# A change to a kernel

A Trainium2 kernel in raw Bass. Each change is traced through the code before it is run; then its result is given, and at the end why.

## The inputs

From the reference program:

~~~python
D_MODEL = 1024
BATCH = 1
SEQ = 1024
DEPTH = 1
DEC_BATCH = 8
DEC_SEQ = 8
PAST_LEN = 512
PAGE_SIZE = 128
DIFF_HEADS = 8
DIFF_HEAD_DIM = 64
DIFF_V_DIM = 2 * DIFF_HEAD_DIM
ROT_DIM = DIFF_HEAD_DIM // 4
ROPE_THETA = 500000.0
Q_BLOCK = 128
RET_HEADS = 4
RET_KEY_DIM = 256
RET_VALUE_DIM = 512
RET_THETA = 10000.0
RET_CHUNK = 128
FFN_HIDDEN = ((8 * D_MODEL // 3 + 255) // 256) * 256
NORM_EPS = 1e-5
NEG_INF = -1e30
DIFF_QK_W = DIFF_HEADS * 2 * DIFF_HEAD_DIM
DIFF_V_W = DIFF_HEADS * DIFF_V_DIM
RET_QK_W = RET_HEADS * RET_KEY_DIM
RET_V_W = RET_HEADS * RET_VALUE_DIM
IN_WIDTHS = (DIFF_QK_W, DIFF_QK_W, DIFF_V_W, RET_QK_W, RET_QK_W, RET_V_W, RET_V_W, D_MODEL, D_MODEL)
IN_W = sum(IN_WIDTHS)
kernel_name = "hybrid_diffattn_retention_decode_step"
F32 = jnp.float32
_drawn_inputs = setup_inputs
def setup_inputs(seed: int = 0) -> dict:
    key = jax.random.key(seed)
    ks = jax.random.split(key, 24)
    n_pages = PAST_LEN // PAGE_SIZE
    n_used = DEC_BATCH * n_pages
    n_phys = n_used + n_used // 4
    page_table = jax.random.permutation(ks[0], n_phys)[:n_used].reshape(DEC_BATCH, n_pages).astype(jnp.int32)
    def nrm(k, shape, scale):
        return scale * jax.random.normal(k, shape, F32)
    return {
        "x_prompt": nrm(ks[1], (BATCH, SEQ, D_MODEL), 1.0),
        "x_sample": nrm(ks[2], (DEC_BATCH, DEC_SEQ, D_MODEL), 1.0),
        "cache_k": nrm(ks[3], (DEPTH, n_phys, PAGE_SIZE, DIFF_HEADS, 2, DIFF_HEAD_DIM), 1.0),
        "cache_v": nrm(ks[4], (DEPTH, n_phys, PAGE_SIZE, DIFF_HEADS, DIFF_V_DIM), 1.0),
        "state_ret": nrm(ks[5], (DEPTH, DEC_BATCH, RET_HEADS, RET_KEY_DIM, RET_VALUE_DIM), 0.5),
        "page_table": page_table,
        "norm_mix_g": 1.0 + nrm(ks[6], (DEPTH, D_MODEL), 0.02),
        "w_in": nrm(ks[7], (DEPTH, D_MODEL, IN_W), D_MODEL ** -0.5),
        "b_gate": nrm(ks[8], (DEPTH, 2 * D_MODEL), 0.02),
        "lambda_q1": nrm(ks[9], (DEPTH, DIFF_HEAD_DIM), 0.1),
        "lambda_k1": nrm(ks[10], (DEPTH, DIFF_HEAD_DIM), 0.1),
        "lambda_q2": nrm(ks[11], (DEPTH, DIFF_HEAD_DIM), 0.1),
        "lambda_k2": nrm(ks[12], (DEPTH, DIFF_HEAD_DIM), 0.1),
        "subln_g": 1.0 + nrm(ks[13], (DEPTH, DIFF_V_DIM), 0.02),
        "w_pa": nrm(ks[14], (DEPTH, DIFF_V_W, D_MODEL), DIFF_V_W ** -0.5),
        "w_pb": nrm(ks[15], (DEPTH, RET_V_W, D_MODEL), RET_V_W ** -0.5),
        "w_o": nrm(ks[16], (DEPTH, D_MODEL, D_MODEL), D_MODEL ** -0.5),
        "norm_ffn_g": 1.0 + nrm(ks[17], (DEPTH, D_MODEL), 0.02),
        "w_gu": nrm(ks[18], (DEPTH, D_MODEL, 2 * FFN_HIDDEN), D_MODEL ** -0.5),
        "w_down": nrm(ks[19], (DEPTH, FFN_HIDDEN, D_MODEL), FFN_HIDDEN ** -0.5),
        "norm_final_g": 1.0 + nrm(ks[20], (D_MODEL,), 0.02),
    }
def setup_inputs(seed=0):
    import zlib
    import numpy as np
    out = dict(_drawn_inputs(seed))
    spreads = {}
    factors = {'b_gate': 8.0,
     'lambda_q1': 8.0,
     'lambda_k1': 8.0,
     'subln_g': 6.538,
     'norm_ffn_g': 4.284,
     'norm_final_g': 2.957}
    for name, (base, spread) in spreads.items():
        noise = np.random.default_rng([zlib.crc32(name.encode()), seed]).standard_normal(out[name].shape)
        drawn = base * np.exp(spread * noise) if base else spread * noise
        out[name] = __import__('jax').numpy.asarray(drawn.astype(out[name].dtype))
    for name, factor in factors.items():
        out[name] = (out[name] * factor).astype(out[name].dtype)
    return out
~~~

## The kernel

This version passes the check below. Parts that the changes do not touch are left out, as marked.

~~~python
import math
from contextlib import ExitStack
import numpy as np
import concourse.bass as bass
from concourse import mybir
F = mybir.dt.float32
R = mybir.dt.float32r
I32 = mybir.dt.int32
BF = mybir.dt.bfloat16
ALU = mybir.AluOpType
ACT = mybir.ActivationFunctionType
AX = mybir.AxisListType
D = 1024
TP = 1024
DB, DS = 8, 8
TS = DB * DS
T = TP + TS
NT = TP // 128 + 1
SAMPLE = NT - 1
KD = D // 128
# ... lines 21 to 23 left out
DH, DHD, DV = 8, 64, 128
# ... lines 25 to 28 left out
NEG = -1e30
EPS = 1e-5
LAM_INIT = 0.8 - 0.6 * math.exp(-0.3 * 0)
WN = 512
N_TM = 14
N_FM = 8
N_GU = FFN // 256
DOWN_K = [8, 8, 6]
CHUNKS = [(0, 384), (384, 384), (768, 320)]
RING = 6
# ... lines 39 to 41 left out
W_TM, W_FM = 0, N_TM
W_PA = W_FM + N_FM
W_PB = W_PA + 2
W_O = W_PB + 4
W_GU = W_O + 2
W_DN = W_GU + N_GU
N_W = W_DN + 2 * len(DOWN_K)
W_NK = [KD] * W_DN + [k for k in DOWN_K for _ in range(2)]
# ... lines 50 to 59 left out
    return sum(len(OPERANDS[plain(m)]) for m in range(n)) + (OPERANDS[plain(n)].index(name) if name else 0)
def v_step(n, name):
    return sum(len(V_STEPS[plain(m)]) for m in range(n)) + V_STEPS[plain(n)].index(name) + 1
# ... lines 63 to 68 stand in the diff
    return TS if t == SAMPLE else 128
def banks_before(w):
    n = 0
    for v in range(w):
        if v == W_GU:
            n += 2 * NT
        n += 0 if W_GU <= v < W_DN else NT if v < W_FM or W_O <= v < W_GU or v >= W_DN else 12
    return n + (2 * NT if w == W_GU else 0)
class Count:
# ... lines 78 to 85 left out
    def value(self):
        return self.n if self.i is None else self.i * self.per + self.n
# ... lines 88 to 92 left out
def hybrid_layer(nc, x_prompt, x_sample, cache_k, cache_v, state_ret, page_table, norm_mix_g, w_in, b_gate,
                 lambda_q1, lambda_k1, lambda_q2, lambda_k2, subln_g, w_pa, w_pb, w_o, norm_ffn_g, w_gu,
                 w_down, norm_final_g, c_ident, c_rope_diff, c_rope_ret, c_causal, c_comb,
# ... lines 96 to 98 left out
    sb = lambda name, shape, dt=F, st=ctx: st.enter_context(nc.sbuf_tensor(name, shape, dt))
# ... lines 100 to 105 left out
    ident = sb("ident", [128, 128])
    gain = sb("gain", [128, T])
    rope_diff = sb("rope_diff", [128, NT, 2, 16])
    stage = [sb(f"stage{h}", [128, KD // 2, WN]) for h in range(2)]
    w_h = [sb(f"w_h{s}", [128, KD, WN], R) for s in range(2)]
    w_l = [sb(f"w_l{s}", [128, KD, WN], R) for s in range(2)]
    edge = sb("edge", [128, 3328])
    bias = sb("bias", [128, 16])
    ss = sb("ss", [128, NT])
    rstd = sb("rstd", [128, NT])
    newton = sb("newton", [128, NT])
    ones = sb("ones", [128, 1])
# ... lines 118 to 136 left out
    xt_h1, xt_l1, xs_hl1, acc1 = activations(1, st)
    st.close()
    st = ExitStack()
    xt_h2, xt_l2, xs_hl2, acc2 = activations(2, st)
    st.close()
    x_rows = acc1[:, :].rearrange("p (t d) -> p t d", d=D)
# ... lines 143 to 145 left out
    stage_loaded = [sem("stage_loaded0"), sem("stage_loaded1")]
    ones_set = sem("ones_set")
# ... lines 148 to 150 left out
    w_high = sem("w_high")
    w_split = sem("w_split")
    bank_full = sem("bank_full")
    mix_full, mix_free = sem("mix_full"), sem("mix_free")
    bank_free = sem("bank_free")
    x_loaded = [sem(f"x_loaded{i}") for i in range(3)]
    const_loaded = sem("const_loaded")
    ident_loaded = sem("ident_loaded")
    gain_loaded = sem("gain_loaded")
    dve_step = sem("dve_step")
    norm_sems = {n: {k: sem(f"{k}_{n}") for k in ("squares", "variance", "deviation", "scaled", "high")
                     if (n, k) != ("final", "high")} for n in ("mix", "ffn", "final")}
# ... lines 163 to 170 left out
    def w_source(w):
        if w < W_PA:
            return w_in[0].rearrange("(k p) n -> p k n", p=128)[:, :, w * WN:(w + 1) * WN]
        if w < W_PB:
            return w_pa[0].rearrange("(k p) n -> p k n", p=128)[:, :, (w - W_PA) * WN:(w - W_PA + 1) * WN]
        if w < W_O:
            half, n = divmod(w - W_PB, 2)
            return w_pb[0].rearrange("(k p) n -> p k n", p=128)[:, half * KD:(half + 1) * KD, n * WN:(n + 1) * WN]
        if w < W_GU:
            return w_o[0].rearrange("(k p) n -> p k n", p=128)[:, :, (w - W_O) * WN:(w - W_O + 1) * WN]
        chunk, n = divmod(w - W_DN, 2)
        k0 = sum(DOWN_K[:chunk])
        return w_down[0].rearrange("(k p) n -> p k n", p=128)[:, k0:k0 + DOWN_K[chunk], n * WN:(n + 1) * WN]
    def load_half(sp, src, h, nk=KD):
        lo, hi = 4 * h, min(4 * h + 4, nk)
        mid = (lo + hi) // 2
        for a, b in ((lo, mid), (mid, hi)):
            sp.dma_start(stage[h][:, a - lo:b - lo, :], src[:, a:b, :]).then_inc(stage_loaded[h], 16)
    def load_w_half(sp, w, h):
# ... lines 190 to 196 stand in the diff
            load_w_half(sp, w, h)
    def load_w_in(sp, i, w):
# ... lines 199 to 209 stand in the diff
        for h in range(2):
            for u in range(2):
                sp.dma_start(stage[h][:, :, 256 * u + 128 * (n % 2):256 * u + 128 * (n % 2) + 128],
                             src[:, 4 * h:4 * h + 4, u * FFN + n * 128:u * FFN + (n + 1) * 128]).then_inc(
                                 stage_loaded[n % 2], 16)
    def gpsimd_program(pool):
        def split(w, s, nk=KD, used=None, beat=None, done=None, no=None, loaded=None):
            if used is not None:
                pool.wait_ge(bank_full, used)
            if done is not None:
                pool.wait_ge(op_done, done)
            no, loaded = (w, w * 32) if no is None else (no, loaded)
            for h in range(2):
                lo, hi = 4 * h, min(4 * h + 4, nk)
                pairs = [(k, k + 1) for k in range(lo, hi)]
                pool.wait_ge(stage_loaded[h], loaded + 32)
                for a, b in pairs:
                    src = stage[h][:, a - lo:b - lo, :]
                    if beat is not None:
                        pool.wait_ge(mix_ready, beat + (8 * h + a - lo) * 13 // 16 + 1)
# ... lines 230 to 236 stand in the diff
                    last = nc.gpsimd.tensor_tensor(w_l[s][:, a:b, :], stage[h][:, a - lo:b - lo, :],
                                                   w_h[s][:, a:b, :].bitcast(F), ALU.subtract)
                last.then_inc(w_split, 1)
# ... lines 240 to 247 stand in the diff
                assert banks_before(v + 1) - banks_before(v - 1) == step or v + 2 >= w0 + 2 * n
                assert banks_before(v - 1) == banks_before(w0 - 1) + (v - w0) // 2 * step
                assert banks_before(v) == banks_before(w0) + (v - w0) // 2 * step
            with pool.Fori(0, n) as i:
                split(i * 2 + w0, w0 % 2, used=i * step + banks_before(w0 - 1))
                split(i * 2 + (w0 + 1), (w0 + 1) % 2, used=i * step + banks_before(w0))
        split_loop(2, 4)
        for w in range(W_VR, W_FM + 2):
            i = w - W_VR - 1
            split(w, w % 2, used=banks_before(w - 1), beat=max(0, 16 * i - 2) if 0 <= i < 4 else None)
        split_loop(16, 4)
        for w in range(W_PB, W_GU):
            split(w, w % 2, used=banks_before(w - 1))
        for n in range(PAIRS):
            for name in OPERANDS[plain(n)]:
                o = operand(n, name)
                pool.wait_ge(op_high, o + 1)
                nc.gpsimd.tensor_tensor(op_l(o), op_source(n, name), op_h(o).bitcast(F), ALU.subtract).then_inc(op_split, 1)
        for w in range(W_DN, N_W):
            first = {W_DN: operand(PAIRS - 1), W_DN + 1: N_OPERANDS}
            split(w, w % 2, W_NK[w], used=None if w in first else banks_before(w - 1), done=first.get(w),
                  no=tile_no(w), loaded=32 * W_GU + 64 * N_GU + 32 * (w - W_DN))
    def act_square(act, tag, src, t):
        p, squares = rows(t), norm_sems[tag]["squares"]
        if t:
            act.wait_ge(squares, t)
        nc.scalar.activation(edge[0:p, 2176:3200], src[0:p, t, :], ACT.Square,
                             accum_out=ss[0:p, t:t + 1]).then_inc(squares, 1)
    def act_deviation(act, tag, t):
        p, s = rows(t), norm_sems[tag]
        act.wait_ge(s["variance"], t + 1)
        nc.scalar.activation(rstd[0:p, t:t + 1], ss[0:p, t:t + 1], ACT.Sqrt).then_inc(s["deviation"], 1)
    def dve_rstd(dve, tag, t):
        p, s = rows(t), norm_sems[tag]
        v, y, z = ss[0:p, t:t + 1], rstd[0:p, t:t + 1], newton[0:p, t:t + 1]
        dve.wait_ge(s["squares"], t + 1)
        nc.vector.tensor_scalar(v, v, 1.0 / D, EPS, ALU.mult, ALU.add).then_inc(s["variance"], 1)
        dve.wait_ge(s["deviation"], t + 1)
        dstep.done(nc.vector.reciprocal(y, y))
        dstep.wait(dve)
        dstep.done(nc.vector.scalar_tensor_tensor(z, y, v, y, ALU.mult, ALU.mult))
        dstep.wait(dve)
        dstep.done(nc.vector.tensor_scalar(z, z, -0.5, 1.5, ALU.mult, ALU.add))
        dstep.wait(dve)
        dstep.done(nc.vector.tensor_tensor(y, y, z, ALU.mult))
        dstep.wait(dve)
# ... lines 294 to 297 left out
    def dve_scale_tile(dve, tag, src, t, place=None):
        p, s = rows(t), norm_sems[tag]
        if place is not None and t >= 2:
            dve.wait_ge(bank_full, place(1) + 1)
        nc.vector.scalar_tensor_tensor(scaled_rows(tag, t), src[0:p, t, :], rstd[0:p, t:t + 1], gain[0:p, 0:D], ALU.mult,
                                       ALU.mult).then_inc(s["scaled"], 1)
    def pe_norm_tile(pe, tag, t, place):
        p, (full, free, bank) = rows(t), norm_banks[tag]
        pe.wait_ge(norm_sems[tag]["scaled"], t + 1)
        for b in range(2):
            g = place(b)
            pe.wait_ge(free, g + 1)
            for k in range(4):
                last = nc.tensor.transpose(psum[:, bank(g), 128 * k:128 * k + p],
                                           scaled_rows(tag, t)[:, (4 * b + k) * 128:(4 * b + k + 1) * 128], ident[0:p, 0:p])
            last.then_inc(full, 1)
    def transposed(tag, g, t):
        return psum[:, norm_banks[tag][2](g), :].rearrange("p (k n) -> p k n", k=4)[:, :, 0:rows(t)]
    def act_high_tile(act, tag, t, place, xh, xs):
        for b in range(2):
            g = place(b)
            act.wait_ge(norm_banks[tag][0], g + 1)
            if t == SAMPLE:
                nc.scalar.copy(xs[:, 4 * b:4 * b + 4, 0:TS], transposed(tag, g, t))
            nc.scalar.copy(xh[:, 4 * b:4 * b + 4, t * 128:t * 128 + rows(t)],
                           transposed(tag, g, t)).then_inc(norm_sems[tag]["high"], 1)
    def dve_low_tile(dve, tag, t, place, xh, xl, xs):
        for b in range(2):
            g = place(b)
            dve.wait_ge(norm_sems[tag]["high"], 2 * t + b + 1)
            ks = slice(4 * b, 4 * b + 4)
            high = xh[:, ks, t * 128:t * 128 + rows(t)].bitcast(F)
            if t == SAMPLE:
# ... lines 331 to 345 stand in the diff
                at = slice(t * 128, t * 128 + 128)
                if t == SAMPLE:
                    passes = ((xs[:, k, :], w_h), (xs[:, k, :], w_l))
                else:
                    passes = ((xh[:, k, at], w_h), (xl[:, k, at], w_h), (xh[:, k, at], w_l))
                for n, (x, w) in enumerate(passes):
                    last = nc.tensor.matmul(psum[:, bank, :], x, w[s][:, k, :], start=k == 0 and n == 0,
                                            stop=k == nk - 1 and n == len(passes) - 1)
            last.then_inc(bank_full, 1)
            if behind is not None:
                behind(t)
    def pe_feature_tile(pe, xh, xl, s, split, g, order=range(4), free=None, ready=None, beside=None):
        for j, m in enumerate(order):
            for c in range(3):
                count, bank = g(3 * j + c)
                if c == 0:
                    pe.wait_ge(bank_free, count + 3)
            for k in range(KD):
                if beside is not None:
                    beside(j, k)
                if j == 0 and k % 4 == 0:
                    pe.wait_ge(w_split, split + k // 4)
                if j == 0 and ready is not None:
                    pe.wait_ge(*ready(k))
                for n, (w, x) in enumerate(((w_h, xh), (w_h, xl), (w_l, xh))):
                    for c, (a, width) in enumerate(CHUNKS):
                        ins = nc.tensor.matmul(psum[:, g(3 * j + c)[1], 0:width], w[s][:, k, m * 128:(m + 1) * 128],
                                               x[:, k, a:a + width], start=k == 0 and n == 0,
                                               stop=k == KD - 1 and n == 2)
                        if k == KD - 1 and n == 2:
                            ins.then_inc(bank_full, 1)
                if free is not None and j == 3 and k < KD - 1:
# ... lines 378 to 386 stand in the diff
        def load_x(t):
            sp.dma_start(x_rows[0:rows(t), t, :], token_rows(x_prompt, x_sample, t)).then_inc(x_loaded[x_group(t)], 16)
        load_x(0)
# ... lines 390 to 402 stand in the diff
            sp.sem_inc(stored[s], 16)
        sp.wait_ge(mix_full, 2 * NT)
# ... lines 405 to 411 stand in the diff
                sp.wait_ge(roped, n_roped)
            if n_raw is not None:
                sp.wait_ge(raw_ready, n_raw)
# ... lines 415 to 437 left out
    G_TM = 0
    def pe_project(pe):
        pe.wait_ge(ident_loaded, 16)
# ... lines 441 to 468 stand in the diff
                t, g = u % NT, G_TM + u
                act.wait_ge(bank_full, i * (2 * NT) + (g + 1))
                act.wait_ge(stored[u % 3], i * (16 * 6) + 16 * (u // 3 + 1))
                slot = edge[0:rows(t), u % 3 * WN:(u % 3 + 1) * WN]
                nc.scalar.copy(slot, psum[0:rows(t), g % RING, :]).then_inc(raw_ready, 1)
                if t == SAMPLE:
                    act.wait_ge(raw_ready, i * (2 * NT) + (u + 1))
                    nc.scalar.copy(edge[0:TS, 2560:3072], psum[TS:2 * TS, g % RING, :]).then_inc(half_ready, 1)
# ... lines 477 to 483 left out
        act_gates(act)
    dstep = Count(dve_step)
# ... lines 486 to 498 stand in the diff
            dve.wait_ge(half_ready, n_half)
            return nc.vector.tensor_tensor(p, p, edge[0:TS, 2560:3072], ALU.add)
        def rotate_diff(u):
            p, t = rows(u % NT), u % NT
            slot = edge[0:p, u % 3 * WN:(u % 3 + 1) * WN].rearrange("p (g d) -> p g d", d=DHD)
# ... lines 504 to 521 left out
                    rotate(u)
                dstep.end(n)
        def copies(first, n):
# ... lines 525 to 531 stand in the diff
        dve_kr_decode(dve)
        dve_vr_attention(dve)
        dve.wait_ge(roped, 8 * NT + 6)
# ... lines 535 to 549 left out
    mix = att_view(TP)
    mix_t = att_view(TP)
    k_t = [att_view(HALF) for _ in range(3)]
    k_t = [k_t[1], k_t[2], k_t[0]]
    q_t = [att_view(HALF) for _ in range(2)]
    v_in = [att_view(HALF).rearrange("p (b d) -> p b d", d=DV) for _ in range(3)]
# ... lines 556 to 564 stand in the diff
    att_const = sem("att_const")
    lam_step = sem("lam_step")
    mask_ready = sem("mask_ready")
# ... lines 568 to 584 left out
    for h in range(DH):
        X_AT[h * NQ], X_AT[h * NQ + 1] = ("K", 2 * h + 1), ("Q", 2 * h + 1)
        if h:
            X_AT[h * NQ + 2] = ("O", 2 * h - 1)
        if h + 1 < DH:
            X_AT[h * NQ + 3], X_AT[h * NQ + 4] = ("Q", 2 * h + 2), ("K", 2 * h + 2)
        X_AT[h * NQ + 6] = ("O", 2 * h)
    X_LAST = ("O", 2 * DH - 1)
    X_ORDER = [("K", 0), ("Q", 0)] + [X_AT[n] for n in range(STEPS) if n in X_AT] + [X_LAST]
    X_LOADS = [x for x in X_ORDER if x[0] != "O"]
# ... lines 595 to 611 left out
    def sp_att_constants(sp):
        sp.dma_start(causal, c_causal).then_inc(att_const, 16)
        for n, v in enumerate((lambda_q1, lambda_q2, lambda_k1, lambda_k2)):
            sp.dma_start(lam_in[:, n, :], v[0].partition_broadcast(128)).then_inc(att_const, 16)
        with nc.allow_non_contiguous_dma(reason="one gain a partition"):
            sp.dma_start(sub_gain[:, :], subln_g[0].rearrange("(p o) -> p o", o=1)).then_inc(att_const, 16)
# ... lines 618 to 686 left out
    def pe_vr_attention(pe):
# ... lines 688 to 751 left out
        pe.wait_ge(mask_ready, 2)
        scores(0)
        project(AHEAD - 7)
        for n in range(STEPS):
            before, behind = groups_in(n)
# ... lines 757 to 766 left out
    def act_vr_attention(act):
# ... lines 768 to 775 left out
        def keys(x):
            act.wait_ge(x_full, x_index(x) + 1)
            nc.scalar.copy(k_t[x[1] % 3], psum[:, XB, :]).then_inc(x_read, 1)
        def out_rows(n):
            qb, half = n % NQ, n // 4
            act.wait_ge(out_full, n + 1)
            if n % 4 == 0 and half >= 2:
                act.wait_ge(x_full, x_index(("O", half - 2)) + 1)
# ... lines 784 to 794 left out
        for n in range(STEPS):
# ... lines 796 to 807 left out
            if n == 1:
                act.wait_ge(s_norm, 3)
                nc.scalar.activation(o_square, o_square, ACT.Sqrt).then_inc(s_norm, 1)
# ... lines 811 to 816 left out
    def act_att_constants(act):
        act.wait_ge(att_const, 96)
        nc.scalar.copy(causal_b, causal).then_inc(mask_ready, 1)
        nc.scalar.copy(ident_b, ident[:, :]).then_inc(mask_ready, 1)
        act.wait_ge(lam_step, 1)
        nc.scalar.activation(lam_exp[:, :], lam_sum[:, :], ACT.Exp).then_inc(lam_step, 1)
    def dve_att_constants(dve):
        dve.wait_ge(att_const, 96)
        dstep.done(nc.vector.tensor_tensor(lam_prod, lam_in[:, 0:2, :], lam_in[:, 2:4, :], ALU.mult))
        dstep.wait(dve)
        nc.vector.tensor_reduce(lam_sum[:, :], lam_prod, AX.X, ALU.add).then_inc(lam_step, 1)
    def dve_lambda(dve):
        dve.wait_ge(lam_step, 2)
# ... lines 830 to 834 left out
    def dve_vr_attention(dve):
# ... lines 836 to 854 left out
        def queries(x):
            dve.wait_ge(x_full, x_index(x) + 1)
            nc.vector.tensor_scalar(q_t[x[1] % 2], psum[:, XB, :], DHD ** -0.5, None, ALU.mult).then_inc(x_read, 1)
# ... lines 858 to 971 left out
    class Beside:
# ... lines 973 to 975 left out
        def to(self, kg):
            while self.at is not None and self.at < kg:
                self.at = next(self.steps, None)
    def pe_token_groups(pe, w0):
        for u in range(VR_UNITS):
            w, t, g = w0 + u // NT, u % NT, NT * w0 + u
            if u >= 2 or w0 != W_KR:
# ... lines 983 to 989 stand in the diff
                else:
                    passes = ((xt_h1[:, k, at], w_h), (xt_l1[:, k, at], w_h), (xt_h1[:, k, at], w_l))
# ... lines 992 to 997 left out
    def act_token_unit(act, w0, u):
# ... lines 999 to 1001 left out
        nc.scalar.copy(edge[0:rows(t), u % 3 * WN:(u % 3 + 1) * WN],
                       psum[0:rows(t), VB + u % 2, :]).then_inc(raw_ready, 1)
        act.wait_ge(raw_ready, g + 1)
        if t == SAMPLE:
            act.wait_ge(roped, 4 * NT + 2 + u // NT * NT if w0 == W_KR else 8 * NT + 2 + u // NT)
            nc.scalar.copy(edge[0:TS, 2560:3072], psum[TS:2 * TS, VB + u % 2, :]).then_inc(half_ready, 1)
            act.wait_ge(half_ready, w0 + u // NT + 1)
        act.sem_inc(bank_free, 1)
    def sp_kr_decode(sp):
# ... lines 1011 to 1038 left out
            load_rope(u)
        for s in range(3):
            sp.wait_ge(stored[s], 16 * (1 + G_KR // 3))
# ... lines 1042 to 1049 stand in the diff
        for s in range(DB):
            at = dec_kg(s)
            if s == 0:
# ... lines 1053 to 1072 left out
    def pe_kr_decode(pe):
# ... lines 1074 to 1134 left out
        pe.wait_ge(bank_free, RING + G_KR)
# ... lines 1136 to 1158 left out
    def act_kr_decode(act):
# ... lines 1160 to 1163 left out
        def page(s, p):
            for e in range(2):
                act.wait_ge(page_full, 8 * s + 2 * p + e + 1)
                act.wait_ge(half_scored, max(8 * s + 2 * p + e - 1, 0))
                nc.scalar.copy(page_t[e], psum[:, PT_ + e, :]).then_inc(page_ready, 1)
        act.wait_ge(new_full, 1)
        nc.scalar.copy(k_new_t, psum[:, 0, :].rearrange("p (h t) -> p h t", h=DH)).then_inc(new_t_ready[0], 1)
        beside = Beside(unit_steps())
        for s in range(DB):
# ... lines 1173 to 1185 left out
            nc.scalar.copy(s_mix_t[0:DS, NPG, :], psum[0:DS, BM, NPG * TS:(NPG + 1) * TS]).then_inc(s_mix_ready, 1)
# ... lines 1187 to 1189 left out
            nc.scalar.copy(o_rows, psum[:, BQ, 0:256]).then_inc(s_rows_ready, 1)
# ... lines 1191 to 1541 left out
    def pe_gates(pe):
        def sample_piece(row, x):
# ... lines 1544 to 1583 left out
            if (m, x) == (7, 4):
                pe.wait_ge(nn_ready, i + 1)
                pe.wait_ge(ns_ready, 2 * DB * (i + 1))
                for v in range(VT):
                    last = nc.tensor.transpose(psum[:, BN, v * 128:(v + 1) * 128], nr_rows[:, v * 128:(v + 1) * 128],
                                               ident[:, :])
                last.then_inc(nrr_full, 1)
        def last_row():
            row = ROWS - 1
            w, m, s = W_FM + row // 4, row % 4, row // 4 % 2
            for k in range(KD):
                for c, (a, width) in enumerate(CHUNKS):
# ... lines 1596 to 1598 left out
                    elif k == 0:
                        pe.wait_ge(bank_free, RING + G_FM + gate_holder(q) + 1)
                    sample_piece(row, 3 * k + c)
                    for n, (wt, x) in enumerate(((w_h, xt_h1), (w_h, xt_l1), (w_l, xt_h1))):
# ... lines 1603 to 1609 left out
        def gate_groups():
            for q in range(3 * ROWS - 3):
# ... lines 1612 to 1616 left out
                    pe.wait_ge(x_read, len(X_ORDER))
                else:
                    pe.wait_ge(bank_free, RING + G_FM + q - 1)
# ... lines 1620 to 1626 stand in the diff
                    if k == KD - 1:
                        last.then_inc(bank_full, 1)
                    yield
# ... lines 1630 to 1634 left out
        def transposes(c):
            pe.wait_ge(rc_loaded, 32 * (c + 1))
            pe.wait_ge(pt_ready, c)
            for x, a in ((rq_in, 0), (rk_in, KT)):
                for k in range(KT):
                    last = nc.tensor.transpose(psum[:, BT, (a + k) * 128:(a + k + 1) * 128], x[:, k * 128:(k + 1) * 128],
                                               ident[:, :])
# ... lines 1642 to 1697 left out
    def act_gates(act):
        def sample_piece(row, x):
            g, r = divmod(row, 4)
            i, m = divmod(row, 8)
            if (m, x) == (0, 14):
                act.wait_ge(nt_full, i + 1)
                nc.scalar.copy(nqk_t, psum[:, BN, 0:2 * KT * TS].rearrange("p (k n) -> p k n", n=TS)).then_inc(nt_read, 1)
# ... lines 1705 to 1709 left out
            if (m, x) == (1, 9):
                act.wait_ge(nr_full, 2 * i + 1)
                act.wait_ge(nrr_full, i)
                nc.scalar.copy(nr_rows, psum[:, BA, :]).then_inc(nr_read, 1)
# ... lines 1714 to 1716 left out
        def unit(q):
# ... lines 1718 to 1731 left out
            else:
# ... lines 1733 to 1739 left out
                if c == 2:
                    act.wait_ge(bank_free, RING + G_FM + q + 1)
# ... lines 1742 to 1756 left out
        def chunk_t(c):
            act.wait_ge(rt_full, c + 1)
            act.wait_ge(ro_full, c)
            nc.scalar.copy(qk_t, psum[:, BT, :].rearrange("p (k n) -> p k n", n=128)).then_inc(rt_read, 1)
# ... lines 1761 to 1984 left out
    G_M, G_O, G_O1 = banks_before(W_PA), banks_before(W_O), banks_before(W_O) + NT
# ... lines 1986 to 1991 left out
    def o1_place(*what):
        return G_O1 + O1_ORDER.index(what)
# ... lines 1994 to 2012 left out
    def act_refill(act, q, k):
# ... lines 2014 to 2018 left out
        if q < N_MERGE:
            act.wait_ge(xin_loaded[n % 3], 16 * (n // 3 + 1))
            nc.scalar.copy(xt_h2[:, k, :], refill_source(q, n)).then_inc(xh_ready, 1)
        else:
            act.wait_ge(merged, (N_MERGE - 1) * UNITS + k + 1)
            nc.scalar.copy(xs_hl2[:, k, 0:TS], m_t[:, k, TP:T])
            nc.scalar.copy(xt_h2[:, k, 0:TP], m_t[:, k, 0:TP]).then_inc(xh_ready, 1)
    def dve_refill(dve, q, k):
        n = q * KD + k
        dve.wait_ge(xh_ready, n + 1)
        if q < N_MERGE:
            nc.vector.tensor_tensor(xt_l2[:, k, :], refill_source(q, n), xt_h2[:, k, :].bitcast(F),
                                    ALU.subtract).then_inc(xt_ready, 1)
        else:
            nc.vector.tensor_tensor(xs_hl2[:, k, TS:2 * TS], m_t[:, k, TP:T], xs_hl2[:, k, 0:TS].bitcast(F), ALU.subtract)
            nc.vector.tensor_tensor(xt_l2[:, k, 0:TP], m_t[:, k, 0:TP], xt_h2[:, k, 0:TP].bitcast(F),
                                    ALU.subtract).then_inc(xt_ready, 1)
    def sp_finish(sp):
# ... lines 2037 to 2057 left out
        for t in range(NT):
            sp.dma_start(h_rows[0:rows(t), t, :], token_rows(x_prompt, x_sample, t)).then_inc(x_loaded[x_group(t)], 16)
# ... lines 2060 to 2078 left out
        for t in range(NT):
            sp.dma_start(h_rows[0:rows(t), t, :], h_keep[t * 128:t * 128 + rows(t), :]).then_inc(x_loaded[x_group(t)], 16)
        def load_h(c, t):
            n, nk, k0 = c * NT + t, DOWN_K[c], sum(DOWN_K[:c])
            if n >= 2:
                sp.wait_ge(xt_ready, (N_MERGE + 1) * KD + n - 1)
            sp.dma_start(edge[:, XIN[n % 2]:XIN[n % 2] + nk * rows(t)].rearrange("p (k n) -> p k n", k=nk),
                         h_t[k0 * 128:(k0 + nk) * 128, t * 128:t * 128 + rows(t)].rearrange(
# ... lines 2087 to 2099 left out
        for c in range(1, len(DOWN_K)):
# ... lines 2101 to 2104 left out
            if c + 1 < len(DOWN_K):
# ... lines 2106 to 2109 left out
        for s in range(2):
            sp.wait_ge(a_stored[s], 16 * DH)
        sp.wait_ge(copied, 16 * 4 * NT)
# ... lines 2113 to 2128 stand in the diff
        pe.wait_ge(bank_free, RING + G_GU)
        def plain_pair(n):
            for block, names in enumerate((("A11", "A12"), ("A21", "A22"))):
                if n:
                    pe.wait_ge(v_done, v_step(n - 1, "g" if block == 0 and plain(n - 1) else "h" if plain(n - 1) else "c12"))
                for k in range(KD):
# ... lines 2135 to 2137 left out
                    for i, (w, x) in enumerate(((op_h, xt_h2), (op_h, xt_l2), (op_l, xt_h2))):
# ... lines 2139 to 2143 left out
        def product(n, name, x):
            o, no = operand(n, name), fast_no(n, name)
            if no >= 4:
                m, j = divmod(no - 4, 7)
                pe.wait_ge(v_done, v_step(FRONT + m, READ_BY[OPERANDS[False][j]]))
            elif no < 3:
                pe.wait_ge(v_done, v_step(FRONT - 1, "g" if no == 0 else "h"))
            pe.wait_ge(op_split, o + 1)
            for c in range(2):
                at = slice(HC * c, HC * (c + 1))
                for k in range(4):
                    for i, (w, low) in enumerate(((op_h, False), (op_h, True), (op_l, False))):
                        last = nc.tensor.matmul(psum[:, 2 * (no % 4) + c, 0:HC], w(o)[:, k, :], x_piece(x, k, low)[:, at],
# ... lines 2157 to 2174 left out
        def last_pair_read(t):
            if t == 3:
                pe.wait_ge(v_done, v_step(PAIRS - 1, "h"))
# ... lines 2178 to 2184 stand in the diff
        act.wait_ge(bank_full, g + 1)
        nc.scalar.copy(edge[0:TS, 2560:3072], psum[TS:2 * TS, g % RING, :]).then_inc(half_ready, 1)
        act.wait_ge(half_ready, n)
    def act_finish(act):
# ... lines 2189 to 2191 left out
        act_half(act, G_O + SAMPLE, N_TM + 1)
        def high_operand(q):
            made = op_after(q)
            if made is None:
# ... lines 2196 to 2200 left out
            if name[0] == "A":
                act.wait_ge(stage_loaded[n % 2], stage_loads(n))
            else:
                act.wait_ge(sums_ready, 2 * (n - FRONT) + (2 if name == "S4" else 1))
            nc.scalar.copy(op_h(o), op_source(n, name)).then_inc(op_high, 1)
        def high_sums(k):
            act.wait_ge(t_step, 3 * k + 1)
            for t in range(1, 5):
                last = nc.scalar.copy(t_piece(t, k, False), t_sum(t, k))
            last.then_inc(t_step, 1)
        for t in range(NT + 2):
            if t == SAMPLE:
                act.wait_ge(norm_sems["ffn"]["squares"], t)
                act_half(act, o1_place("O", t), N_TM + 2)
            if 1 <= t <= NT:
                act_deviation(act, "ffn", t - 1)
            if t < NT:
                act.wait_ge(bank_free, RING + o1_place("O", t) + 1)
# ... lines 2219 to 2221 left out
            if 1 <= t <= SLOTS:
                if t == 1:
                    act.wait_ge(bank_full, G_O + NT)
# ... lines 2225 to 2232 left out
        def first_product(n):
            act.wait_ge(op_done, operand(n, "A11") + 1)
            act.wait_ge(v_done, v_step(n - 1, "h" if plain(n - 1) else "g2"))
            nc.scalar.copy(halves(part_a), both(n, "A11")).then_inc(s_done, 1)
# ... lines 2237 to 2257 left out
        def high(c, t):
            n, nk = c * NT + t, DOWN_K[c]
# ... lines 2260 to 2265 left out
            nc.scalar.copy(dst, edge[:, XIN[n % 2]:XIN[n % 2] + nk * rows(t)].rearrange("p (k n) -> p k n", k=nk)).then_inc(
# ... lines 2267 to 2269 left out
        for w in range(W_DN, N_W):
# ... lines 2271 to 2275 left out
            if w == N_W - 1:
                for t in range(NT - 1):
                    act.wait_ge(bank_free, RING + g + t + 1)
# ... lines 2279 to 2286 left out
        act.wait_ge(bank_free, RING + banks_before(N_W))
        act_square(act, "final", h_rows, SAMPLE)
        act_deviation(act, "final", SAMPLE)
    def dve_finish(dve):
        dve.wait_ge(state_stored, 16 * RH)
        for q in range(N_MERGE):
            for f in range(UNITS):
# ... lines 2294 to 2304 left out
                dve.wait_ge(bank_free, RING + G_M + 3 * (n + 1))
# ... lines 2306 to 2311 left out
        def add_rows(t, n, g, half):
# ... lines 2313 to 2318 left out
            nc.vector.tensor_tensor(h, h, psum[0:rows(t), g % RING, :], ALU.add).then_inc(bank_free, 1)
        for t in range(NT):
            dve.wait_ge(x_loaded[x_group(t)], 2 * X_GROUPS[x_group(t)] * 16)
            add_rows(t, 0, G_O + t, N_TM + 1)
        dve.wait_ge(gain_loaded, 32)
# ... lines 2324 to 2331 left out
        def sum_t(k):
            if k == 0:
                dve.wait_ge(copied, 16 * 3 * NT)
                dve.wait_ge(bank_full, banks_before(W_GU))
# ... lines 2336 to 2346 left out
            nc.vector.tensor_tensor(t_sum(4, k), t_sum(2, k), t_sum(4, k), ALU.subtract).then_inc(t_step, 1)
# ... lines 2348 to 2352 left out
        def sum_weights(n):
            dve.wait_ge(stage_loaded[n % 2], stage_loads(n))
# ... lines 2355 to 2361 left out
            nc.vector.tensor_tensor(a21, a11, a21, ALU.subtract).then_inc(sums_ready, 1)
        def last_sum(n):
# ... lines 2364 to 2366 left out
            nc.vector.tensor_tensor(a12, a12, s2_sum, ALU.subtract).then_inc(sums_ready, 1)
# ... lines 2368 to 2381 left out
        def fast_steps(n, name):
# ... lines 2383 to 2403 left out
            if name == "A22":
                dve.wait_ge(op_done, operand(n, "A22") + 1)
                dve.wait_ge(v_done, v_step(n, "c22"))
                nc.vector.tensor_tensor(halves(a), halves(a), both(n, "A22"), ALU.subtract).then_inc(v_done, 1)
# ... lines 2408 to 2430 left out
        def low(c, t):
            n, nk = c * NT + t, DOWN_K[c]
# ... lines 2433 to 2438 left out
            nc.vector.tensor_tensor(dst, src, high.bitcast(F), ALU.subtract).then_inc(xt_ready, 1)
        for t in range(3):
            low(0, t)
        for w in range(W_DN, N_W):
            c, n = divmod(w - W_DN, 2)
            for t in range(NT):
                if c == 0 and n == 0 and t + 3 < NT:
                    low(0, t + 3)
                if w == W_DN:
                    dve.wait_ge(x_loaded[x_group(t)], 3 * X_GROUPS[x_group(t)] * 16)
# ... lines 2449 to 2451 left out
                if w == N_W - 1:
                    if t == 0:
                        dve.wait_ge(gain_loaded, 48)
# ... lines 2455 to 2482 left out
def tables():
# ... lines 2484 to 2499 left out
    causal = np.where(i[:, None] >= i[None, :], 0.0, NEG).astype(f)
# ... lines 2501 to 2544 left out
~~~

## The check

Each version is built for the chip and then run in the instruction-level simulator with its race detector on. The run must end, and the outputs must be finite and agree with the reference within bounds. A version can fail by a data race, a semaphore race, a deadlock, NaN or inf, wrong values, a read of memory that it has not written, or a refusal by the build. The simulator fills memory that was never written with NaN and refuses most reads of bytes that still belong to an earlier tile. The race detector takes semaphore waits and drains, with what follows from them, as order. Queue order serves between TensorE's matmuls and transposes, except in the row-tile case below; on another engine it does not order a compute instruction's write after an earlier compute instruction's read, whatever the distance. It also counts as data races, when nothing orders them, two engines on one PSUM bank and 32-partition quadrant, reads included; two matmuls from different row tiles of one tiling mode into one bank and quadrant; and two Pool instructions in which different Q7 cores both read or both write the same 16 partitions, the cores being counted from each operand's start partition. A wait on an engine's compute instruction covers its earlier compute instructions. Most reads of SBUF or PSUM bytes last written under another tensor's name are refused, padding included.

## Change 1, to the kernel above

~~~diff
--- before.py
+++ after.py
@@ -63,6 +63,9 @@
 def s_step(n, name):
     return sum(len(S_STEPS[plain(m)]) for m in range(n)) + S_STEPS[plain(n)].index(name) + 1
 N_OPERANDS = operand(PAIRS)
+PIECES = 2 * KD - 4
+def split_count(w, h):
+    return KD * w + 4 * (h + 1) if w < 2 else PIECES + 2 * w + h + 1
 def tile_no(w):
     return w - N_GU if w >= W_DN else w
 def rows(t):
@@ -190,7 +193,7 @@
         if w == W_DN:
             sp.wait_ge(op_split, N_OPERANDS)
         elif w >= 1:
-            sp.wait_ge(w_split, 2 * (tile_no(w) - 1) + h + 1)
+            sp.wait_ge(w_split, split_count(tile_no(w) - 1, h))
         load_half(sp, w_source(w), h, W_NK[w])
     def load_w(sp, w):
         for h in range(2):
@@ -199,11 +202,11 @@
         col = i * (2 * WN) + w * WN
         src = w_in[0].rearrange("(k p) n -> p k n", p=128)[:, :, bass.ds(col, WN)]
         for h in range(2):
-            sp.wait_ge(w_split, i * 4 + (2 * (w - 1) + h + 1))
+            sp.wait_ge(w_split, i * 4 + (PIECES + 2 * (w - 1) + h + 1))
             load_half(sp, src, h)
     def load_pair(sp, n):
         if n < 2:
-            sp.wait_ge(w_split, 2 * W_GU)
+            sp.wait_ge(w_split, PIECES + 2 * W_GU)
         else:
             sp.wait_ge(op_split, operand(n - 1))
         src = w_gu[0].rearrange("(k p) n -> p k n", p=128)
@@ -230,7 +233,7 @@
                     last = nc.gpsimd.tensor_tensor(w_h[s][:, a:b, :], src, one.unsqueeze(1).to_broadcast([128, b - a, WN]),
                                                    ALU.mult)
                 last.then_inc(w_high, 1)
-                pool.wait_ge(w_high, no * 2 + (h + 1))
+                pool.wait_ge(w_high, no * 2 + (PIECES + h + 1))
                 for a, b in pairs:
                     if beat is not None:
                         pool.wait_ge(mix_ready, beat + (8 * h + 4 + a - lo) * 13 // 16 + 1)
@@ -240,8 +243,14 @@
         nc.gpsimd.memset(ones[:, :], 1.0).then_inc(ones_set, 1)
         nc.gpsimd.memset(exponent[:, :], -0.5).then_inc(ones_set, 1)
         pool.wait_ge(ones_set, 2)
-        split(0, 0)
-        split(1, 1)
+        def first_low(w):
+            for k in range(KD):
+                pool.wait_ge(w_high, KD * w + k + 1)
+                nc.gpsimd.tensor_tensor(w_l[w][:, k, :], stage[k // 4][:, k % 4, :], w_h[w][:, k, :].bitcast(F),
+                                        ALU.subtract).then_inc(w_split, 1)
+        first_low(0)
+        pool.wait_ge(mix_free, 2 + 2 * (NT - 1))
+        first_low(1)
         def split_loop(w0, n):
             step = banks_before(w0 + 1) - banks_before(w0 - 1)
             for v in range(w0, w0 + 2 * n, 2):
@@ -331,15 +340,18 @@
                 nc.vector.tensor_tensor(xs[:, ks, TS:2 * TS], transposed(tag, g, t), high, ALU.subtract)
             nc.vector.tensor_tensor(xl[:, ks, t * 128:t * 128 + rows(t)], transposed(tag, g, t), high,
                                     ALU.subtract).then_inc(norm_banks[tag][1], 1)
-    def pe_token_tile(pe, xh, xl, xs, s, split, g, nk=KD, ready=None, ahead=None, behind=None):
+    def pe_token_tile(pe, xh, xl, xs, s, split, g, nk=KD, ready=None, ahead=None, behind=None, pieces=False,
+                      inside=None):
         for t in range(NT):
             if ahead is not None:
                 ahead(t)
             count, bank = g(t)
             pe.wait_ge(bank_free, count + 1)
             for k in range(nk):
-                if t == 0 and k % 4 == 0:
-                    pe.wait_ge(w_split, split + k // 4)
+                if inside is not None and (t, k) in inside:
+                    pe_norm_tile(pe, "mix", inside[t, k], lambda b: 2 * inside[t, k] + b)
+                if t == 0 and (pieces or k % 4 == 0):
+                    pe.wait_ge(w_split, split + (k if pieces else k // 4))
                 state = ready(t, k) if ready is not None else None
                 if state is not None:
                     pe.wait_ge(*state)
@@ -378,9 +390,9 @@
                     ins.then_inc(free, 1)
     def sp_load_gain(sp, g):
         sp.dma_start(gain[:, 0:D], g.partition_broadcast(128)).then_inc(gain_loaded, 16)
-    X_GROUPS = [1, 3, NT - 4]
+    X_GROUPS = [1, 1, NT - 2]
     def x_group(t):
-        return 0 if t == 0 else 1 if t < 4 else 2
+        return min(t, 2)
     def token_rows(x, xs, t):
         return x[0, t * 128:(t + 1) * 128, :] if t < SAMPLE else xs.rearrange("b t d -> (b t) d")
     def sp_project(sp):
@@ -390,13 +402,13 @@
         sp_load_gain(sp, norm_mix_g[0])
         sp.dma_start(ident[:, :], c_ident).then_inc(ident_loaded, 16)
         load_half(sp, w_source(0), 0)
-        for t in range(1, 4):
-            load_x(t)
+        load_x(1)
         load_half(sp, w_source(0), 1)
-        for t in range(4, NT):
+        for t in range(2, NT):
             load_x(t)
         load_w(sp, 1)
         sp.dma_start(rope_diff[:, :, :, :], c_rope_diff).then_inc(const_loaded, 16)
+        sp_att_constants(sp)
         with nc.allow_non_contiguous_dma(reason="16 biases a partition"):
             sp.dma_start(bias[:, :], b_gate[0].rearrange("(m p) -> p m", p=128)).then_inc(const_loaded, 16)
         for s in range(3):
@@ -405,7 +417,6 @@
         sp.wait_ge(const_loaded, 32)
         sp.dma_start(pages, page_table.rearrange("(o b) n -> o (b n)", o=1)).then_inc(const_loaded, 16)
         sp.wait_ge(const_loaded, 48)
-        sp_att_constants(sp)
         def store(i, j, t, n_roped, n_raw):
             u = NT * j + t
             if n_roped is not None:
@@ -441,28 +452,45 @@
         pe_norm_tile(pe, "mix", 0, lambda b: b)
         def token_tiles(i, **more):
             for j in range(2):
-                pe_token_tile(pe, xt_h1, xt_l1, xs_hl1, j, i * 4 + (2 * j + 1),
-                              lambda t: (i * (2 * NT) + (G_TM + NT * j + t), (G_TM + NT * j + t) % RING),
-                              **(more if j == 0 else {}))
-        ahead_of = {0: [1], 1: [2, 3], 2: [4], 3: [5, 6], 4: [7], 5: [8]}
-        def ahead(t):
-            for u in ahead_of.get(t, []):
-                pe_norm_tile(pe, "mix", u, lambda b: 2 * u + b)
-        token_tiles(0, ahead=ahead, ready=lambda t, k: (mix_free, 2 + 2 * (t + 1)) if k == 0 else None)
+                pe_token_tile(pe, xt_h1, xt_l1, xs_hl1, j, i * 4 + (PIECES + 2 * j + 1),
+                              lambda t: (i * (2 * NT) + (G_TM + NT * j + t), (G_TM + NT * j + t) % RING))
+        inside = {(0, 7): 1, (1, 4): 2, (2, 2): 3, (2, 7): 4, (3, 4): 5, (4, 1): 6, (4, 6): 7, (5, 4): 8}
+        for j in range(2):
+            pe_token_tile(pe, xt_h1, xt_l1, xs_hl1, j, KD * j + 1, lambda t: (G_TM + NT * j + t, (G_TM + NT * j + t) % RING),
+                          ready=None if j else lambda t, k: (mix_free, 2 + 2 * t + k // 4 + 1) if k % 4 == 0 else None,
+                          pieces=True, inside=None if j else inside)
         with pe.Fori(1, W_KR // 2) as i:
             token_tiles(i)
         pe_kr_decode(pe)
         pe_vr_attention(pe)
         pe_gates(pe)
     def act_project(act):
-        for t in range(NT + 2):
-            if 1 <= t <= NT:
-                act_deviation(act, "mix", t - 1)
-            if t < NT:
-                act.wait_ge(x_loaded[x_group(t)], X_GROUPS[x_group(t)] * 16)
-                act_square(act, "mix", x_rows, t)
-            if t >= 2:
-                act_high_tile(act, "mix", t - 2, lambda b: 2 * (t - 2) + b, xt_h1, xs_hl1)
+        def first_high(w, ks):
+            for k in ks:
+                act.wait_ge(stage_loaded[k // 4], 32 * w + (16 if w == 0 and k % 4 < 2 else 32))
+                nc.scalar.copy(w_h[w][:, k, :], stage[k // 4][:, k % 4, :]).then_inc(w_high, 1)
+        def square(t):
+            act.wait_ge(x_loaded[x_group(t)], X_GROUPS[x_group(t)] * 16)
+            act_square(act, "mix", x_rows, t)
+        def high_tile(t):
+            act_high_tile(act, "mix", t, lambda b: 2 * t + b, xt_h1, xs_hl1)
+        act.wait_ge(ones_set, 2)
+        nc.scalar.activation(rstd[:, 0:1], ones[:, :], ACT.Sqrt)
+        square(0)
+        act_deviation(act, "mix", 0)
+        first_high(0, range(4))
+        high_tile(0)
+        square(1)
+        first_high(0, [4])
+        act_deviation(act, "mix", 1)
+        first_high(0, [5, 6, 7])
+        for t in range(2, NT):
+            square(t)
+            act_deviation(act, "mix", t)
+            high_tile(t - 1)
+            if 4 <= t < 8:
+                first_high(1, [2 * (t - 4), 2 * (t - 4) + 1])
+        high_tile(NT - 1)
         act_att_constants(act)
         with act.Fori(0, W_KR // 2) as i:
             for u in range(2 * NT):
@@ -486,13 +514,19 @@
     def dve_project(dve):
         dve.sem_inc(bank_free, RING)
         dve.sem_inc(mix_free, 2)
-        dve.wait_ge(gain_loaded, 16)
-        for t in range(NT + 1):
-            if t < NT:
-                dve_rstd(dve, "mix", t)
-                dve_scale_tile(dve, "mix", x_rows, t)
-            if t:
-                dve_low_tile(dve, "mix", t - 1, lambda b: 2 * (t - 1) + b, xt_h1, xt_l1, xs_hl1)
+        def low_tile(t):
+            dve_low_tile(dve, "mix", t, lambda b: 2 * t + b, xt_h1, xt_l1, xs_hl1)
+        for t in range(NT):
+            if t == 1:
+                low_tile(0)
+            dve_rstd(dve, "mix", t)
+            if t == 0:
+                dve.wait_ge(gain_loaded, 16)
+            if t > 1:
+                low_tile(t - 1)
+            dve_scale_tile(dve, "mix", x_rows, t)
+        dve_att_constants(dve)
+        low_tile(NT - 1)
         dve.wait_ge(const_loaded, 32)
         def combine(i, u, n_half):
             p = edge[0:TS, u % 3 * WN:(u % 3 + 1) * WN]
@@ -525,7 +559,6 @@
             with dve.Fori(first, first + n) as i:
                 for j in range(2):
                     combine(i, NT * j + SAMPLE, i * 2 + (j + 1)).then_inc(roped, 1)
-        dve_att_constants(dve)
         rotations(0, 2, rotate_diff, 0)
         copies(2, 1)
         dve_lambda(dve)
@@ -556,9 +589,9 @@
     qk_in = [att_view(HALF).rearrange("p (b d) -> p b d", d=128) for _ in range(2)]
     o_half = [edge[:, 1536 + HALF * s:1536 + HALF * (s + 1)].rearrange("p (b d) -> p b d", d=DV) for s in range(2)]
     a_out = [gain[:, HALF * s:HALF * (s + 1)] for s in range(2)]
-    causal = gain[:, 0:128]
-    lam_in = gain[:, 128:384].rearrange("p (n d) -> p n d", d=DHD)
-    lam_prod = gain[:, 384:512].rearrange("p (n d) -> p n d", d=DHD)
+    causal = edge[:, 1664:1792]
+    lam_in = edge[:, 1792:2048].rearrange("p (n d) -> p n d", d=DHD)
+    lam_prod = edge[:, 3200:3328].rearrange("p (n d) -> p n d", d=DHD)
     causal_b = edge[:, 3072:3136].bitcast(BF)
     ident_b = edge[:, 3136:3200].bitcast(BF)
     o_squared = edge[:, 3200:3328]
@@ -983,7 +1016,7 @@
                 pe.wait_ge(bank_free, RING + g - 1)
             for k in range(KD):
                 if t == 0 and k % 4 == 0:
-                    pe.wait_ge(w_split, 2 * w + k // 4 + 1)
+                    pe.wait_ge(w_split, split_count(w, k // 4))
                 at, s = slice(t * 128, t * 128 + 128), w % 2
                 if t == SAMPLE:
                     passes = ((xs_hl1[:, k, :], w_h), (xs_hl1[:, k, :], w_l))
@@ -1042,8 +1075,6 @@
         for x, col in ((q_new, QA), (k_new, KA)):
             sp.dma_start(x, proj[TP:T, col:col + D]).then_inc(new_loaded, 16)
         sp.dma_start(comb, c_comb).then_inc(new_loaded, 16)
-        sp.wait_ge(mask_ready, 2)
-        sp.wait_ge(lam_step, 2)
         load_own(0)
         beside = Beside(unit_steps())
         numbers = page_numbers(0)
@@ -1620,7 +1651,7 @@
                 for k in range(KD):
                     sample_piece(row, 8 * c + k)
                     if m == 0 and c == 0 and k % 4 == 0:
-                        pe.wait_ge(w_split, 2 * w + k // 4 + 1)
+                        pe.wait_ge(w_split, split_count(w, k // 4))
                     for n, (wt, x) in enumerate(((w_h, xt_h1), (w_h, xt_l1), (w_l, xt_h1))):
                         last = nc.tensor.matmul(psum[:, BG + q % 2, 0:width], wt[s][:, k, m * 128:(m + 1) * 128],
                                                 x[:, k, a:a + width], start=k == 0 and n == 0, stop=k == KD - 1 and n == 2)
@@ -2113,16 +2144,16 @@
     def pe_finish(pe):
         with pe.Fori(0, N_MERGE) as i:
             for j in range(2):
-                pe_feature_tile(pe, xt_h2, xt_l2, j, i * 4 + (2 * (W_PA + j) + 1),
+                pe_feature_tile(pe, xt_h2, xt_l2, j, i * 4 + split_count(W_PA + j, 0),
                                 lambda c: (i * 24 + (G_M + 12 * j + c), (G_M + 12 * j + c) % RING),
                                 free=xt_free if j else None,
                                 ready=None if j else lambda k: (xt_ready, i * KD + (k + 1)))
-        pe_token_tile(pe, xt_h2, xt_l2, xs_hl2, 0, 2 * W_O + 1, lambda t: (G_O + t, (G_O + t) % RING),
+        pe_token_tile(pe, xt_h2, xt_l2, xs_hl2, 0, split_count(W_O, 0), lambda t: (G_O + t, (G_O + t) % RING),
                       ready=lambda t, k: (xt_ready, N_MERGE * KD + k + 1) if t == 0 else None)
         def behind(t):
             if t >= 2:
                 pe_norm_tile(pe, "ffn", t - 2, lambda b: o1_place("N", t - 2, b))
-        pe_token_tile(pe, xt_h2, xt_l2, xs_hl2, 1, 2 * (W_O + 1) + 1, lambda t: (o1_place("O", t), o1_place("O", t) % RING),
+        pe_token_tile(pe, xt_h2, xt_l2, xs_hl2, 1, split_count(W_O + 1, 0), lambda t: (o1_place("O", t), o1_place("O", t) % RING),
                       behind=behind)
         behind(NT)
         behind(NT + 1)
@@ -2178,7 +2209,7 @@
         for w in range(W_DN, N_W):
             c, n = divmod(w - W_DN, 2)
             g = banks_before(w)
-            pe_token_tile(pe, xt_h2, xt_l2, xs_hl2, w % 2, 2 * tile_no(w) + 1, lambda t: (g + t, (g + t) % RING), DOWN_K[c],
+            pe_token_tile(pe, xt_h2, xt_l2, xs_hl2, w % 2, split_count(tile_no(w), 0), lambda t: (g + t, (g + t) % RING), DOWN_K[c],
                           ahead=last_pair_read if w == W_DN else None,
                           ready=lambda t, k: (xt_ready, (N_MERGE + 1) * KD + c * NT + t + 1) if k == 0 and n == 0 else None)
     def act_half(act, g, n):
~~~

### Trace

1. Hunks, in the diff's order.
- `PIECES`, `split_count`: new numbering of `w_split`.
- `load_w_half`, `load_w_in`, `load_pair`: SP waits on `w_split` before overwriting `stage`.
- `split`: the `w_high` wait gains `PIECES`.
- `split(0, 0)`, `split(1, 1)` become `first_low`: Pool writes `w_l` in eight pieces per tile.
- `pe_token_tile`: `pieces` and `inside` place waits and norm transposes inside the k loop.
- `X_GROUPS`, `x_group`: groups of 1, 1 and 7 loads.
- `sp_project`: x load order; `sp_att_constants` moved earlier.
- `pe_project`, `act_project`, `dve_project`: prologue reordered; ACT makes `w_h` through `first_high`.
- `causal`, `lam_in`, `lam_prod` move from `gain` to `edge`.
- `pe_token_groups`, gates and finish: waits renumbered; two SP waits removed in `sp_kr_decode`.

2. Are the `w_split` counts consistent? KD = 8, so `PIECES` = 12. `first_low` increments eight times per tile: 8 after tile 0, 16 after tile 1. `split_count(0,0)` = 4, `(0,1)` = 8, `(1,0)` = 12, `(1,1)` = 16. Tile 2 half 0 gives 12 + 4 + 1 = 17, the next increment. In the Fori, i = 1, j = 0 waits 4 + 12 + 1 = 17, and j = 1 waits 19. `load_w_in` at i = 1, w = 0 waits 4 + 12 - 2 + 1 = 15, which exceeds the needed 12 if it is reached that way. For w = 2, i = 0 it waits 12 + 2 + 1 = 15, where `split_count(1,0)` is 12. The stricter value is reached by tile 1's own pieces, whose source is already loaded, so it costs time only. `load_pair` waits 12 + 2·W_GU, the total before the pairs. The finish waits use a count with w >= 2, those in the Fori with i * 4 added. The numbering closes.

3. `w_high`: ACT increments 16 times through `first_high`, and `split` at tile 2, half 0 waits 4 + 12 + 1 = 17. This agrees with one increment per half from there.

4. Can the prologue block? PE transposes tile 0 into mix places 0 and 1, allowed by the initial `mix_free` 2. ACT does `square(0)`, the deviation, pieces 0 to 3, then `high_tile(0)`. DVE does rstd 0, scale 0, then low 0, giving `mix_free` 4. PE tile 0 waits 3 at k = 0 and 4 at k = 4, both met. At (0,7) it runs norm tile 1, which needs `scaled` 2 and `mix_free` 4. DVE reaches scale 1 after low 0 and rstd 1, whose square and deviation ACT issues before `high_tile(1)`.
At t = 2 ACT runs square 2, deviation 2, high 1; DVE runs rstd 2, low 1, scale 2; PE at (1,4) needs scaled 3 and `mix_free` 6. At the end, norm 8 sits at (5,4), needing scaled 9, which follows low 7. PE tile 8 waits up to 20, given by low 8. No cycle appears here.

5. Does `first_low(1)` block PE? It waits for 2 + 16 = 18, given by low 7. PE needs w_split 9 only after all of pass j = 0, so norm 7 at (4,6) and the others do not need it. ACT's tile-1 pieces at t = 4 to 7 need `stage_loaded` 64, from `load_w(sp, 1)`, which needs w_split 4 and 8. Tile 0 supplies those. This closes.

6. What does ACT wait for before reading `stage` in tile 0? The line is `act.wait_ge(stage_loaded[k // 4], 32 * w + (16 if w == 0 and k % 4 < 2 else 32))`. For k = 0 and 1 it waits `stage_loaded[0]` >= 16. The increments come from `load_half`, whose loop `for a, b in ((lo, mid), (mid, hi))` issues two DMAs: `stage[0][:, 0:2]` and `stage[0][:, 2:4]`, each `.then_inc(stage_loaded[h], 16)`. SP has no wait between them, so both are in flight on one semaphore.

7. Is the second DMA ordered behind the first by the queue? The Trainium skill's DMA page says that completion is not FIFO per issuing engine, and that when two DMAs in flight share a semaphore a wait for the first one's count can pass through the second one's engine completions. So 16 can be met by the second DMA, or by a mixture, while `stage[0][:, 0:2]` is still being written. ACT then reads `stage[0][:, 0, :]` with no other ordering wait. At k = 4 and 5 the same happens with `stage_loaded[1]` >= 16 over `stage[1][:, 0:2]` and `[2:4]`. The old Pool code waited `loaded + 32`, the full sum of both.

8. Does something else order the first DMA before the copy? ACT's earlier waits are `ones_set`, `x_loaded[0]`, `variance`; SP issues load_x(0) before the weight halves, so none covers it. For k = 2, 3, 6, 7 and for tile 1 the wait is the complete 32 or 64, so those are sound. The fault is confined to four pieces, on every run.

9. X groups: t = 0 and t = 1 each own a semaphore and wait 16; group 2 has seven loads and waits 112. All are complete sums. Later multiples use `X_GROUPS` too.

10. Moved constants: `causal` 1664:1792, `lam_in` 1792:2048 and `lam_prod` 3200:3328 avoid the squares scratch 2176:3200 and slots 0:1536. The six loads sum to 96, the awaited count. `causal_b` at 3072 overlaps the scratch, but `high_tile(8)` waits for `mix_full`, which follows scaled 9 and hence all squares. The placement of `scaled_rows` is left out, so overlap with it is not judged.

11. The warm-up `activation(rstd[:, 0:1], ones[:, :], ACT.Sqrt)` reads `ones` after `ones_set` 2. Its rewrite by the deviation follows `variance`, which follows square 0 on ACT; a wait on an engine's compute instruction covers its earlier compute instructions. Closed.

12. Weighing: the counts, the prologue order and the visible `edge` placement hold. The partial wait at 16 over two unordered DMAs on one semaphore is present on every schedule and is met at the first weight copy. It is a wait that different increments can meet; the data hazard on `stage` follows from it. The forecast is a semaphore race.

Verdict before the run: it fails with a semaphore race (chance of passing: 12 in 100).

### Result

The version failed with a semaphore race.

~~~text
SemaphoreRace: Activation (I-18859) waits for semaphore $100 stage_loaded0 >= 16, which can be met by SP (I-973) (incremented it to 16) and also by SP (I-974) (incremented it to 32): on hardware the wait may pass after either.
~~~

## Trying a fix

Steps 6 to 8 found this. `stage_loaded0 >= 16` is the tile-0 wait in `first_high`, and I-973 and I-974 are the two loads of `load_half`. The piece needs the full 32. The same line mends `stage_loaded[1]`; separate semaphores would disturb counts that `split` and later waits share.

~~~diff
--- before.py
+++ after.py
@@ -468,5 +468,5 @@
         def first_high(w, ks):
             for k in ks:
-                act.wait_ge(stage_loaded[k // 4], 32 * w + (16 if w == 0 and k % 4 < 2 else 32))
+                act.wait_ge(stage_loaded[k // 4], 32 * w + 32)
                 nc.scalar.copy(w_h[w][:, k, :], stage[k // 4][:, k % 4, :]).then_inc(w_high, 1)
         def square(t):
~~~

Both loads of a half are now counted before any of its pieces is read. The next increments follow `w_split` 4 or 8, hence the copies and their waits, so they cannot race. SP issues the tile-0 loads without waiting for ACT, so no cycle arises. The risk is a second fault in the moved constants: `scaled_rows` is left out and might overlap `edge[:, 1664:2048]`. The counts and the prologue order otherwise close. Chance of passing: 80 in 100.

The patched version passed the check.

The run confirms that waiting for the full 32 or 64 clears the race and that the moved constants in `edge` bring no fault in the simulator; the patched version was not run on a chip. The patch cures the fault. It gives up the start of pieces 0, 1, 4 and 5 on the first DMA of their half. A semaphore of its own for that DMA in `load_half` would keep it, if the other waits on `stage_loaded` were recounted to match.

## Why change 1 failed

The rule, from the Trainium skill's DMA page, is that DMAs of one issuing engine need not complete in issue order; of the counts on a semaphore that several in flight share, only the full sum shows that a given one has landed.

In the kernel before the change, Pool's `pool.wait_ge(stage_loaded[h], loaded + 32)` gave this protection. A chip is exposed too: the page reports stale reads on trn2 from this pattern. This kernel on a chip is not run.

The trace in hindsight. The forecast was right, and by the real cause. Steps 6 and 7 decided it, and step 8 rightly limited it to pieces 0, 1, 4 and 5; the message shows only `stage_loaded0`, and the same wait on `stage_loaded[1]` was not reported. Recounted, and holding: `PIECES` 12, `split_count(1,1)` 16, `w_high` 17, tile 8 up to 20, `stage_loaded` 64, group 2 at 112, `att_const` 96. Step 10 left the placement of `scaled_rows` open because its lines are left out. The patched version keeps the rest of the change, so the doubts over the order on PE, ACT and DVE, the new counts and the `edge` placement are settled for the simulator only.

To carry over. When a change splits a consumer's wait so that it starts on the first part of a load, check whether the awaited count is below the full sum of the DMAs in flight on that semaphore. Issue order from one engine does not make a partial sum name the first DMA.
